# A change to a kernel

A Trainium2 kernel in raw Bass. Each change is traced through the code before it is run; then its result is given, and at the end why.

## The inputs

From the reference program:

~~~python
D_MODEL = 1024
BATCH = 1
SEQ = 256
DEPTH = 2
N_A = DEPTH // 2
N_B = DEPTH - N_A
D_FF = 2816
D_RNN = 1280
N_GATE_BLOCKS = 5
GATE_BW = D_RNN // N_GATE_BLOCKS
CONV_WIDTH = 4
LRU_C = 8.0
N_HEADS = 16
HEAD_DIM = D_MODEL // N_HEADS
DILATION_PAIRS = ((128, 1), (512, 4), (2048, 16))
N_GROUPS = len(DILATION_PAIRS)
DEEPNORM_ALPHA = float((2 * DEPTH) ** 0.25)
DEEPNORM_BETA = float((8 * DEPTH) ** -0.25)
LN_EPS = 1e-5
NEG_INF = -1e30
N_META = 16
CHUNK = 128
PAD = (-N_META) % CHUNK
RET_HEADS = 4
RET_DK = 48
RET_DV = 96
RET_QK = RET_HEADS * RET_DK
RET_W = RET_HEADS * RET_DV
POOL_WINDOWS = (2, 4, 8, 16)
POOL_GROUP = 64
POOL_W = len(POOL_WINDOWS) * POOL_GROUP
FOX_HEADS = 6
FOX_DH = 64
FOX_W = FOX_HEADS * FOX_DH
D_MIX = RET_W + POOL_W + FOX_W
IN_SPLITS = (RET_QK, RET_QK, RET_W, RET_W, POOL_W, FOX_W, FOX_W, FOX_W, FOX_HEADS)
D_IN = sum(IN_SPLITS)
D_FF_2 = -(-8 * D_MODEL // (3 * 256)) * 256
ROPE_BASE = 10000.0
NEG_INF_2 = -1e30
def setup_inputs(seed=0):
    out = dict(first_inputs(seed))
    for name, value in second_inputs(seed + 1).items():
        if name != "x":
            out[name + "_2"] = value
    return out
def setup_inputs(seed=0):
    import zlib
    import numpy as np
    out = dict(_drawn_inputs(seed))
    spreads = {}
    factors = {'rg_conv_b': 5.294,
     'rg_gate_b': 8.0,
     'ln_emb_g_2': 5.212,
     'ln_emb_b_2': 5.05,
     'ret_gn_g_2': 8.0,
     'ln1_g_2': 3.87,
     'ln1_b_2': 3.765,
     'ln2_g_2': 4.111,
     'ln2_b_2': 3.903}
    for name, (base, spread) in spreads.items():
        noise = np.random.default_rng([zlib.crc32(name.encode()), seed]).standard_normal(out[name].shape)
        drawn = base * np.exp(spread * noise) if base else spread * noise
        out[name] = __import__('jax').numpy.asarray(drawn.astype(out[name].dtype))
    for name, factor in factors.items():
        out[name] = (out[name] * factor).astype(out[name].dtype)
    return out
~~~

## The kernel

This version passes the check below. Parts that the changes do not touch are left out, as marked.

~~~python
import numpy as np
import concourse.bass as bass
from concourse import mybir
P = 128
D = 1024
KD = D // P
SEQ = 256
META = 16
TOK = SEQ + META
FF = 2816
KF = FF // P
HALF_F = KF // 2
# ... lines 13 to 46 left out
KEYS_ALL = sum(KEY_COLS)
FOX_COLS = tuple(a + n for a, n in zip(QT_AT, QT))
FOX_AT = (0, FOX_COLS[0], FOX_COLS[0] + FOX_COLS[1])
FOX_SCORES = sum(FOX_COLS)
# ... lines 51 to 88 left out
    for st in s:
        st.n0, st.u0 = n, u
# ... lines 91 to 96 left out
def build(nc, x_in, meta_in, par_in, con_in, bias_in, con2_in, poolw_in, weights, out):
# ... lines 98 to 131 left out
    sums = place("sums", [2, TOK])
# ... lines 133 to 188 left out
    rot = place("rot", [4, TOK])
    sqh = place("sqh", [2, TOK])
    assert cursor[0] <= hlo_at + KF * TOK * 4
    cursor[0] = hlo_at + 10 * TOK * 4
    vr_tok = place("vr_tok", [3, RET_HEADS * RET_DV])
    cursor[0] = hlo_at + 16 * TOK * 4
    sel_r = place("sel_r", [FOX_HEADS * P], fp32r)
    c_parts = place("c_parts", [TOK], fp32r)
    assert cursor[0] <= hlo_at + 20 * TOK * 4
    psum = nc.psum_tensor("psum", [P, 8, 512], fp32)
    ps = psum.__enter__()
    sems = []
    def sem(name):
        s = nc.semaphore(name)
        sems.append(s)
        return s.__enter__()
    x_landed = [sem(f"x_landed{i}") for i in range(2)]
    par_landed = sem("par_landed")
    inputs_in = sem("inputs_in")
    zeros = sem("zeros")
    bias_landed = sem("bias_landed")
    con2_landed = sem("con2_landed")
    raw_landed = [sem(f"raw_landed{i}") for i in range(SLOTS)]
    w_hi_done = sem("w_hi_done")
    w_lo_done = sem("w_lo_done")
    chunk_used = sem("chunk_used")
    acc_free = sem("acc_free")
    x_hi_done = sem("x_hi_done")
    x_ready = sem("x_ready")
    ax_done = sem("ax_done")
    gate_done = sem("gate_done")
    h_hi_done = sem("h_hi_done")
    h_ready = sem("h_ready")
    mean_done = sem("mean_done")
    shift_done = sem("shift_done")
# ... lines 224 to 229 stand in the diff
    msq_done = sem("msq_done")
    sq_done = sem("sq_done")
    var_ready = sem("var_ready")
    std_done = sem("std_done")
    rstd_done = sem("rstd_done")
    spread = sem("spread")
    xn_done = sem("xn_done")
    y_done = sem("y_done")
    out_landed = sem("out_landed")
    dve_step = sem("dve_step")
    act_step = sem("act_step")
    ser_e = sem("ser_e")
    spc_done = sem("spc_done")
    u_raw = sem("u_raw")
    pad_zero = sem("pad_zero")
    conv_done = sem("conv_done")
    u_hi_done = sem("u_hi_done")
    u_ready = sem("u_ready")
    tanh_done = sem("tanh_done")
    iu_done = sem("iu_done")
    dec_done = sem("dec_done")
    a2_done = sem("a2_done")
    v_arg = sem("v_arg")
    v_root = sem("v_root")
    gelu_done = sem("gelu_done")
    rg_prod = sem("rg_prod")
    rg_hi = sem("rg_hi")
    rg_ready = sem("rg_ready")
    vT_done = sem("vT_done")
    v_copied = sem("v_copied")
    scored = sem("scored")
    biased = sem("biased")
    nmax_done = sem("nmax_done")
    probs = sem("probs")
    probs_ready = sem("probs_ready")
# ... lines 265 to 296 left out
    block = block_guard.__enter__()
# ... lines 298 to 303 left out
                for j in range(SLOTS):
                    body(i, j)
        else:
            full = start
        for s in range(SLOTS * full, count):
            body(s // SLOTS, s % SLOTS)
    def at(st, i, j):
        return SLOTS * i + (st.n0 + j), (st.n0 + j) % SLOTS, i + (st.n0 + j) // SLOTS
    def ahead(st, i, j):
        cols = st.cols
        if isinstance(i, int) and SLOTS * i + j + AHEAD >= st.chunks:
            if st.next is None:
                return None
            cols = st.next.cols
        return *at(st, i, j + AHEAD), cols
    def early_split(st, i, j):
        return (st.name == "o" or st.name.startswith("mixo")) and isinstance(i, int) and SLOTS * i + j < 2
    norms = [("out0", SEQ, "x"), ("rg_out", SEQ, "x"), ("out1", SEQ, "x"), ("out2", SEQ, "x"),
             ("o", SEQ, "x"), ("out3", SEQ, "y"), ("emb", TOK, "x"), ("mixo0", TOK, "x"),
             ("out4", TOK, "x"), ("mixo1", SEQ, "x"), ("out5", SEQ, "y")]
    norm_no = {name: n for n, (name, _, _) in enumerate(norms)}
    version, versions = {"start": 0}, 1
    for name, _, kind in norms:
        if kind == "x":
            version[name] = versions
            versions += 1
    tok0 = lambda T: TOK - T
    x_of = {}
    now = "start"
    for st in stages:
        x_of[st.name] = version[now]
        if st.name in norm_no:
            now = st.name if st.name in version else "emb"
    tokens = {st.name: SEQ if st.n0 < by_name["mix0"].n0 or st.n0 > by_name["mix1"].n0 else TOK for st in stages}
    h_at = lambda st: META if st.name == "mixo1" else 0
# ... lines 339 to 344 stand in the diff
    @block.sync
    def _(sp):
        def load(st, i, j, first=False):
            n, slot, _ = at(st, i, j)
            if not first:
                sp.wait_ge(w_lo_done, n - SLOTS + 1)
            sp.dma_start(raw[slot][:, 0:st.cols], weights[st.name][SLOTS * i + j]).then_inc(raw_landed[slot], 16)
        for st in stages:
            start = 0
            if st.n0 == 0:
                for j in range(SLOTS):
                    load(st, 0, j, first=True)
                    if j < 2:
                        half = slice(KD // 2 * j, KD // 2 * (j + 1))
                        sp.dma_start(r[:, half, META:TOK], x_in[:, half, :]).then_inc(x_landed[j], 16)
                    if j == 1:
                        sp.dma_start(par[:, :], par_in).then_inc(par_landed, 16)
                sp.dma_start(con[:, :], con_in).then_inc(inputs_in, 16)
                sp.dma_start(r[:, :, 0:META], meta_in).then_inc(inputs_in, 16)
                start = 1
            if st.name == "in1":
                sp.wait_ge(rg_ready, len(H_PARTS))
                sp.dma_start(dist[:, :, :], bias_in).then_inc(bias_landed, 16)
            if st.name == "in3":
                sp.wait_ge(at_ready, PAIRS)
                for j in range(SLOTS):
                    load(st, 0, j)
                    part = slice(N_B * j // SLOTS, N_B * (j + 1) // SLOTS)
                    sp.dma_start(con2[:, part], con2_in[:, part]).then_inc(con2_landed, 16)
                sp.dma_start(poolw[:, :, :, ], poolw_in).then_inc(con2_landed, 16)
                start = 1
            full = st.chunks // SLOTS
            if full - start > 1:
                with sp.Fori(start, full) as i:
                    for j in range(SLOTS):
                        load(st, i, j)
            else:
                full = start
            for s in range(SLOTS * full, st.chunks):
                load(st, s // SLOTS, s % SLOTS)
        for k in range(KD):
            sp.wait_ge(y_done, KD + k + 1)
            sp.dma_start(out[:, k, :], r[:, k, META:TOK]).then_inc(out_landed, 16)
        sp.wait_ge(out_landed, 16 * KD)
    @block.tensor
    def _(pe):
        def products(slot, tile, hi, lo, bank, T, start, stop, rows=P):
            w = slice(tile * P, (tile + 1) * P)
            nc.tensor.matmul(acc(bank, T), whi[slot][0:rows, w], hi, start=start, stop=False)
            nc.tensor.matmul(acc(bank, T), whi[slot][0:rows, w], lo, start=False, stop=False)
            return nc.tensor.matmul(acc(bank, T), wlo[slot][0:rows, w], hi, start=False, stop=stop)
        def x_tile(k, T):
            return x_hi[:, k, tok0(T):TOK], x_lo[:, k, tok0(T):TOK]
        def from_x(st, i, j, bank, behind, arriving=False):
            T = tokens[st.name]
            n, slot, _ = at(st, i, j)
# ... lines 401 to 407 left out
        def first_chunks(st):
            T = tokens[st.name]
# ... lines 410 to 426 left out
        def from_h(st, i, j, tiles, ready=None, begun=None):
# ... lines 428 to 438 left out
        def h_products(st, i, j, k, start, stop):
            T = tokens[st.name]
            t = slice(h_at(st), h_at(st) + T)
# ... lines 442 to 448 left out
        def keep_warm(count):
            for _ in range(count):
                nc.tensor.matmul(acc(7, SEQ), h_hi[:, 0, 0:P], h_hi[:, 0, 0:SEQ], start=True, stop=True)
        def shift(st, i, j):
            if isinstance(i, int) and i == 0 and j == (2 if st.chunks == 2 * KD else 1):
                T = tokens[st.name]
                pe.wait_ge(inputs_in, 32)
                pe.wait_ge(acc_free, st.u0 + 1)
                nc.tensor.matmul(acc(7, T), ones_d, r[:, 0, tok0(T):TOK], start=True, stop=True).then_inc(shift_done, 1)
        def ffn(f):
            st = by_name[f"in{f}"]
            all_from_x(st, lambda i, j: 2 * i + (st.u0 + j // 2 - 1))
            so = by_name[f"out{f}"]
            T = tokens[so.name]
            def half(i, j):
                n, slot, _ = at(so, i, j)
                if j % 2 == 0:
                    pe.wait_ge(acc_free, 2 * i + (so.u0 + j // 2 - 1))
                pe.wait_ge(w_lo_done, n + 1)
                for t in range(HALF_F):
                    k = (j % 2) * HALF_F + t
                    if t == 0 or k >= KF - 2:
                        pe.wait_ge(h_ready, h_base[f] + (HALF_F if k == 0 else KF - 2 if t == 0 else k + 1))
                    last = products(slot, t, h_hi[:, k, 0:T], h_lo[:, k, 0:T], j // 2, T, k == 0, k == KF - 1)
                last.then_inc(chunk_used, 1)
                shift(so, i, j)
            steps(pe, so.chunks, half, start=1)
        def layer_norm(name):
            n = norm_no[name]
            T = norms[n][1]
            t = slice(tok0(T), TOK)
            starts = token_starts(T)
            started = []
            def means(tile, first=False, last=False):
                return nc.tensor.matmul(acc(4, T), ones_d, tile[:, t], start=first, stop=last)
            def token_means(tile, col, last=False):
                for m, c in enumerate(starts):
                    ins = nc.tensor.matmul(ps[:, 5, col + m:col + m + 1], tile[:, c:c + P], ones_d[:, 0:1],
                                           start=not started, stop=last and m == len(starts) - 1, skip_group_check=True)
# ... lines 488 to 494 stand in the diff
                ins.then_inc(mean_done, 1)
                pe.wait_ge(emb_squares, 1)
                ins = token_means(sums[:, 1, :], 4, True)
            else:
                pe.wait_ge(sums_done, norm_stages.index(name) + 1)
                means(sums[:, 0, :], first=True)
                token_means(sums[:, 0, :], 0)
                token_means(sums[:, 1, :], 4)
                pe.wait_ge(acc_free, by_name[name].u0 + by_name[name].units)
                means(r[:, KD - 1, :], last=True).then_inc(mean_done, 1)
                token_means(r[:, KD - 1, :], 0)
                pe.wait_ge(sq_done, KD * (n + 1))
                ins = token_means(sq[:, KD - 1, :], 4, True)
            ins.then_inc(stat_done, 1)
            keep_warm(6)
            pe.wait_ge(rstd_done, n + 1)
            for m, c in enumerate(starts):
                ins = nc.tensor.matmul(ps[:, 6, c - starts[0]:c - starts[0] + P], rstd_t[:, m:m + 1].broadcast_to([P, P]),
                                       ident, start=True, stop=True)
            ins.then_inc(spread, 1)
            keep_warm(12)
        def recurrent():
            st, so = by_name["rg"], by_name["rg_out"]
            pe.wait_ge(acc_free, st.u0)
            first_chunks(st)
            dense = [s for s, (kind, _) in enumerate(RG_ORDER) if kind != "gate"]
            for s in range(FIRST, st.chunks):
                kind, b = RG_ORDER[s]
                i, j = s // SLOTS, s % SLOTS
                if kind != "gate":
                    c = dense.index(s)
                    from_x(st, i, j, c % 4, st.u0 + (dense[c - 4] + 1 if c >= 4 else 0))
                    continue
                n, slot, _ = at(st, i, j)
                pe.wait_ge(w_lo_done, n + 1)
                if b:
                    pe.wait_ge(acc_free, st.u0 + RG_ORDER.index(("gate", b - 1)) + 1)
# ... lines 532 to 542 left out
            def ready(k):
                for n, (first, _) in enumerate(H_PARTS):
# ... lines 545 to 556 left out
        def attention():
# ... lines 558 to 565 left out
            def scores(a):
                hp, rows = a // 2, slice(HD * (a % 2), HD * (a % 2 + 1))
# ... lines 568 to 582 left out
            def values(a):
# ... lines 584 to 588 left out
                col = slice(HD * a, HD * (a + 1))
# ... lines 590 to 624 left out
        def hybrid(l):
# ... lines 626 to 634 left out
            def token_tiles(t):
                return slice(QT_AT[t], QT_AT[t] + QT[t])
            score_bank = lambda h: 2 if h % 2 == 0 else 6
            def fox_scores(h):
                rows = slice(HD * (h % 2), HD * (h % 2 + 1))
# ... lines 640 to 649 left out
                for q, (bank, c) in enumerate(((b, 0), (b, FOX_AT[1]), (b + 1, 0))):
# ... lines 651 to 653 left out
                    parts = slice(LOGIT_ROW, LOGIT_ROW + LOGIT_ROWS)
# ... lines 655 to 671 left out
            def fox_values(h):
# ... lines 673 to 675 left out
                by_values(o, vf_tok, slice(HD * h, HD * (h + 1)), pT_fox[:, h % 2, :]).then_inc(pv_done, 1)
# ... lines 677 to 684 left out
            def ret_scores(h):
                n = RET_HEADS * l + h
                rows = slice(32 * h, 32 * h + 32)
# ... lines 688 to 697 left out
            def ret_values(h):
# ... lines 699 to 703 left out
                by_values(o, vr_tok, slice(RET_DV * h, RET_DV * (h + 1)), s_fox[:, h % 2, 0:KEYS_ALL]).then_inc(ret_o, 1)
# ... lines 705 to 717 left out
            def pool_products():
                pe.wait_ge(pool_done, l + 1)
                pe.wait_ge(ret_std, l + 1)
                for m in range(2):
                    last = nc.tensor.matmul(acc(2 + m, TOK), poolw[:, l, m, :], w_b[:, m, POOL_PAD:], start=True, stop=True)
# ... lines 723 to 755 left out
                    transposes(vf, 3, ((4, 0), (5, 0), (1, 0))).then_inc(vt2_done, 1)
                else:
                    fox_values(h - 1)
                if h == 0:
                    fox_scores(2)
                begin_output(own_tiles[2 * h:2 * h + 2])
                if h == 0:
                    pe.wait_ge(vt2_copied, 2 * l + 2)
                fox_transposed(h)
                if h == FOX_HEADS - 2:
                    pe.wait_ge(at_ready, PAIRS + 3 * l + 1)
                    begin_output([(j, MIX_K - 3) for j in range(2)])
            pe.wait_ge(at_ready, PAIRS + 3 * l + 2)
            begin_output([(j, MIX_K - 2) for j in range(2)])
            fox_values(FOX_HEADS - 1)
            ready = lambda k: pe.wait_ge(at_ready, PAIRS + 3 * l + k - (MIX_K - 3) + 1)
            steps(pe, so.chunks, lambda i, j: from_h(so, i, j, MIX_K, ready=ready, begun=early))
        pe.wait_ge(zeros, 1)
        for _ in range(8):
            nc.tensor.matmul(acc(7, SEQ), sums[:, 0, 0:P], sums[:, 0, 0:SEQ], start=True, stop=True)
        ffn(0)
        layer_norm("out0")
        recurrent()
        layer_norm("rg_out")
        ffn(1)
        layer_norm("out1")
        keys_values()
        ffn(2)
        layer_norm("out2")
        attention()
        layer_norm("o")
        ffn(3)
        layer_norm("out3")
        layer_norm("emb")
        for l in range(LAYERS_2):
            hybrid(l)
# ... lines 792 to 797 stand in the diff
        def link(ins):
            own[0] += 1
            ins.then_inc(act_step, 1)
            act.wait_ge(act_step, own[0])
        def round_chunk(n, slot, rnd, cols, count=1):
            act.wait_ge(raw_landed[slot], 16 * rnd + 16)
            if not isinstance(n, int) or n >= SLOTS:
                act.wait_ge(chunk_used, n - SLOTS + 1)
            nc.scalar.activation(whi[slot][:, 0:cols], raw[slot][:, 0:cols], ACT.Copy).then_inc(w_hi_done, count)
        def next_chunk(st, i, j, count=1):
            a = ahead(st, i, j)
            if a:
                round_chunk(*a, count)
        def round_ahead(st, i, j, count=1):
            if early_split(st, i, j):
                return
            if st.name in behind_norm and isinstance(i, int) and i == 0:
                if j < 2:
                    next_chunk(st, i, j + 2)
                n, t = last_norm
                for k in range((0, 0, 2, 5)[j], (0, 2, 5, KD)[j]):
                    nc.scalar.activation(ax[:, k, t], r[:, k, t], ACT.Identity, scale=ALPHA,
                                         bias=ab[:, KD * n + k:KD * n + k + 1]).then_inc(ax_done, 1)
            else:
                next_chunk(st, i, j, count)
        last_norm = []
        def before_norm(st):
            nc.scalar.activation(spare[:, :], eps[:, :], ACT.Sqrt)
            if st.next:
                round_chunk(*ahead(st.next, 0, 0))
        def start():
            round_chunk(0, 0, 0, stages[0].cols)
            for k in range(KD):
                act.wait_ge(x_landed[k // (KD // 2)], 16)
                nc.scalar.activation(x_hi[:, k, META:TOK], r[:, k, META:TOK], ACT.Copy).then_inc(x_hi_done, 1)
                if k == 1:
                    round_chunk(1, 1, 0, stages[0].cols)
            act.wait_ge(par_landed, 16)
            nc.scalar.activation(ab[:, :], par[:, C_B:C_B + N_LN * KD], ACT.Copy, scale=ALPHA)
            link(nc.scalar.activation(lser[:, 0, :], par[:, C_LAM:C_LAM + KR], ACT.Abs))
            nc.scalar.activation(lser[:, 1, :], lser[:, 0, :], ACT.Exp, scale=-1.0).then_inc(ser_e, 1)
        def first_ax(half):
            for k in range(KD // 2 * half, KD // 2 * (half + 1)):
                nc.scalar.activation(ax[:, k, META:TOK], r[:, k, META:TOK], ACT.Copy, scale=ALPHA).then_inc(ax_done, 1)
        def ffn(f):
            st = by_name[f"in{f}"]
            T = tokens[st.name]
            def step(i, j):
# ... lines 846 to 848 left out
                if j % 2 == 0:
                    p = 2 * i + j // 2
                    act.wait_ge(chunk_used, SLOTS * i + (st.n0 + j + 1))
                    act.wait_ge(acc_free, 2 * i + (st.u0 + j // 2 - 1))
                    nc.scalar.activation(sgate[:, j // 2, 0:T], acc(j, T), ACT.Silu).then_inc(gate_done, 1)
            steps(act, st.chunks, step, start=1)
            so = by_name[f"out{f}"]
            def out_step(i, j):
                round_ahead(so, i, j)
                if j % 2:
                    if isinstance(i, int) and SLOTS * i + j == so.chunks - 1:
                        before_norm(so)
                    square(so, 2 * i, j // 2)
            steps(act, so.chunks, out_step, start=1)
        def square(st, i, j):
            T = tokens[st.name]
            t = slice(tok0(T), TOK)
            if isinstance(i, int) and i + j == 0:
                return
            if isinstance(i, int) and i + j == 1:
                act.wait_ge(shifted, norm_stages.index(st.name) + 1)
                nc.scalar.activation(sq[:, 0, t], r[:, 0, t], ACT.Square).then_inc(sq_done, 1)
            act.wait_ge(acc_free, i + (st.u0 + j + 1))
            nc.scalar.activation(sq[:, i + j, t], r[:, i + j, t], ACT.Square).then_inc(sq_done, 1)
        def squares(st):
            def step(i, j):
                m = SLOTS * i + j
                round_ahead(st, i, j)
                if m == st.chunks - 1:
                    before_norm(st)
                if m:
                    square(st, 0, m - 1)
            steps(act, st.chunks, step)
            square(st, 0, st.chunks - 1)
        def layer_norm(name):
            n = norm_no[name]
            _, T, kind = norms[n]
            t = slice(tok0(T), TOK)
# ... lines 887 to 894 stand in the diff
            else:
                ns = norm_stages.index(name)
                nc.scalar.activation(msq[:, 0:nt], ps[:, 5, 0:nt], ACT.Square).then_inc(msq_done, 1)
                act.wait_ge(var_ready, ns + 1)
                nc.scalar.activation(std_t[:, 0:nt], var_t[:, 0:nt], ACT.Sqrt, bias=eps[:, 0:1]).then_inc(std_done, 1)
            nxt = None if name == "out3" else by_name["out3" if name == "emb" else name].next
            if nxt:
                round_chunk(*ahead(nxt, 0, 1))
            b = lambda k: par[:, C_B + KD * n + k:C_B + KD * n + k + 1]
            for k in range(KD):
                act.wait_ge(xn_done, KD * n + k + 1)
                if kind == "x":
                    nc.scalar.activation(x_hi[:, k, t], r[:, k, t], ACT.Identity, bias=b(k)).then_inc(x_hi_done, 1)
                else:
                    nc.scalar.activation(r[:, k, t], r[:, k, t], ACT.Identity, bias=b(k)).then_inc(y_done, 1)
            last_norm[:] = n, t
        def recurrent():
            st = by_name["rg"]
            col = lambda c, k: par[:, c + k:c + k + 1]
            def round_u(m):
                act.wait_ge(conv_done, m + 1)
                nc.scalar.activation(h_hi[:, KR + m, 0:SEQ], uc[:, m, :], ACT.Copy).then_inc(u_hi_done, 1)
            def tanh(m):
                nc.scalar.activation(tnh[:, m, :], dec[:, m, :], ACT.Tanh, scale=spc[:, m:m + 1]).then_inc(tanh_done, 1)
            def decay(m):
                act.wait_ge(tanh_done, m + 1)
                nc.scalar.activation(dec[:, m, :], dec[:, m, :], ACT.Exp, scale=nspc[:, m:m + 1]).then_inc(dec_done, 1)
            def decay_squared(half):
                act.wait_ge(dec_done, 5 * half + 5)
                if half:
                    act.wait_ge(v_arg, 1)
                nc.scalar.activation(a2[:, :, :], dec[:, 5 * half:5 * half + 5, :], ACT.Square).then_inc(a2_done, 1)
            def root(half):
                c = slice(5 * half, 5 * half + 5)
                act.wait_ge(v_arg, half + 1)
                nc.scalar.activation(tnh[:, c, :], tnh[:, c, :], ACT.Sqrt).then_inc(v_root, 1)
            def gelu(part):
                first, end = H_PARTS[part]
                act.wait_ge(acc_free, st.u0 + RG_ORDER.index(("y", end - 1)) + 1)
                nc.scalar.activation(ybr[:, first:end, :], ybr[:, first:end, :], ACT.Gelu_apprx_tanh).then_inc(gelu_done, 1)
            def round_result(part):
                first, end = H_PARTS[part]
                act.wait_ge(rg_prod, part + 1)
                nc.scalar.activation(h_hi[:, first:end, 0:SEQ], dec[:, first:end, :], ACT.Copy).then_inc(rg_hi, 1)
            act.wait_ge(pad_zero, 1)
            for s, (kind, m) in enumerate(RG_ORDER):
# ... lines 941 to 964 left out
                if kind == "u":
                    bank = acc((m % 4), SEQ)
                    if m >= 2:
                        act.wait_ge(conv_done, m - 1)
                    nc.scalar.activation(upad[:, m % 2, CONV - 1:], bank, ACT.Copy).then_inc(u_raw, 1)
                    nc.scalar.activation(uc[:, m, :], bank, ACT.Identity, scale=col(C_CW, (CONV - 1) * KR + m),
                                         bias=col(C_CB, m)).then_inc(acc_free, 1)
                elif kind == "gate":
                    for d in range(2):
                        nc.scalar.activation(dec[:, 2 * m + d, :], acc(4 + d, SEQ), ACT.Sigmoid, bias=col(C_GB, 2 * m + d))
                    for d in range(2):
                        last = nc.scalar.activation(ybr[:, 2 * m + d, :], acc(6 + d, SEQ), ACT.Sigmoid,
                                                    bias=col(C_GB, KR + 2 * m + d))
                    last.then_inc(acc_free, 1)
                else:
                    act.wait_ge(iu_done, m // 2 + 1)
                    nc.scalar.activation(ybr[:, m, :], acc((KR + m) % 4, SEQ), ACT.Copy).then_inc(acc_free, 1)
# ... lines 982 to 985 left out
        def keys_values():
            st = by_name["kv"]
            for s in range(2 * KD):
# ... lines 989 to 991 left out
                nc.scalar.activation(dst, acc(s % SLOTS, SEQ), ACT.Copy).then_inc(acc_free, 1)
            act.wait_ge(vT_done, 1)
            for t in range(2):
                for half in range(2):
                    nc.scalar.activation(v_tok[:, t, 512 * half:512 * half + 512], ps[:, 4 + 2 * t + half, :],
                                         ACT.Copy).then_inc(v_copied, 1)
        def attention():
            st = by_name["q"]
            def query(s):
# ... lines 1001 to 1005 left out
                nc.scalar.activation(qT[:, hp % 2, s % GROUPS, :], acc(two_banks(s), SEQ), ACT.Copy,
# ... lines 1007 to 1014 left out
            def copy_transposed(a):
# ... lines 1016 to 1018 left out
                nc.scalar.activation(pT[:, a % 2, :], ps[:, 5, 0:SCORES], ACT.Copy).then_inc(pT_copied, 1)
            def round_output(hp):
                act.wait_ge(pv_done, 2 * hp + 2)
                nc.scalar.activation(h_hi[:, hp, 0:SEQ], acc(6 + hp % 2, SEQ), ACT.Copy).then_inc(at_hi, 1)
# ... lines 1023 to 1045 left out
        def hybrid(l):
            st = by_name[f"mix{l}"]
            f0 = FOX_HEADS * l
            lr = slice(LOGIT_ROW, LOGIT_ROW + LOGIT_ROWS)
            def tile(s):
                src = acc(two_banks(s), TOK)
# ... lines 1052 to 1073 left out
                nc.scalar.activation(dst, src, ACT.Copy, scale=scale).then_inc(acc_free, 1)
# ... lines 1075 to 1081 left out
            def copy_transposed(h):
# ... lines 1083 to 1085 left out
                for k in range(3):
                    c = slice(KEY_AT[k], KEY_AT[k] + KEY_COLS[k])
                    last = nc.scalar.activation(pT_fox[0:QT[k], h % 2, c], ps[0:QT[k], 4, c], ACT.Copy)
                last.then_inc(pT_copied, 1)
            def round_output(hp):
                act.wait_ge(pv_done, HEADS + f0 + 2 * hp + 2)
                nc.scalar.activation(h_hi[:, RET_HEADS + 2 + hp, :], acc(5, TOK), ACT.Copy).then_inc(at_hi, 1)
            def copy_values(n, dst, banks):
                cols = FOX_W
                act.wait_ge(vt2_done, 2 * l + n + 1)
                for t in range(3):
                    last = nc.scalar.activation(dst[0:QT[t], t, 0:cols], ps[0:QT[t], banks[t], 0:cols], ACT.Copy)
                last.then_inc(vt2_copied, 1)
            out_bank = (4, 5, 6, 7)
            hd = slice(0, RET_DV)
            for s in range(WIN_TILES):
# ... lines 1102 to 1106 left out
                if 3 <= n < 3 + RET_HEADS:
                    h = n - 3
                    act.wait_ge(ret_o, RET_HEADS * l + h + 1)
                    nc.scalar.activation(osb[hd, h, :], ps[hd, out_bank[h], 0:TOK], ACT.Copy).then_inc(ret_osb, 1)
# ... lines 1111 to 1119 left out
                if n == 7:
                    act.wait_ge(ret_s, RET_HEADS * (l + 1))
                    nc.scalar.activation(sel_r[lr, :], con2[lr, B_SEL:B_SEL + FOX_HEADS * P], ACT.Copy).then_inc(sel_done, 1)
# ... lines 1123 to 1126 left out
                if n == 12:
                    act.wait_ge(pool_mm, l + 1)
                    for m in range(2):
                        nc.scalar.activation(h_hi[:, RET_HEADS + m, :], acc(2 + m, TOK), ACT.Copy,
# ... lines 1131 to 1158 left out
        layer_norm("out3")
        layer_norm("emb")
# ... lines 1161 to 1165 left out
    @block.vector
    def _(dve):
# ... lines 1168 to 1174 left out
        def rest_of_chunk(n, slot, rnd, cols):
            dve.wait_ge(w_hi_done, n + 1)
            V.tensor_tensor(wlo[slot][:, 0:cols], raw[slot][:, 0:cols], f(whi[slot][:, 0:cols]),
                            ALU.subtract).then_inc(w_lo_done, 1)
# ... lines 1179 to 1199 left out
        def start():
            V.memset(sums[:, :, :], 0.0).then_inc(zeros, 1)
# ... lines 1202 to 1204 left out
            for k in range(KD):
                dve.wait_ge(x_hi_done, k + 1)
                V.tensor_tensor(x_lo[:, k, META:TOK], r[:, k, META:TOK], f(x_hi[:, k, META:TOK]),
                                ALU.subtract).then_inc(x_ready, 1)
# ... lines 1209 to 1212 left out
            dve.wait_ge(ser_e, 1)
            for n in ((0,), (1, 2), (3, 4), (5,))[part]:
                log1p(n, lser[:, 1, :], s, s2, p)
            if part == 3:
                link(V.scalar_tensor_tensor(s, p, 1.0, s, ALU.add, ALU.mult))
                link(V.tensor_scalar(s2, par[:, C_LAM:C_LAM + KR], -1.0, 0.0, ALU.mult, ALU.max))
                link(V.scalar_tensor_tensor(s, s, 2.0, s2, ALU.mult, ALU.add))
                link(V.tensor_scalar(nspc[:, :], s, -8.0, None, ALU.mult))
                V.tensor_scalar(spc[:, :], s, 8.0, None, ALU.mult).then_inc(spc_done, 1)
        def ffn(fn):
            st = by_name[f"in{fn}"]
            T = tokens[st.name]
            h0 = h_base[fn]
            def step(i, j):
                rest_ahead(st, i, j)
                if fn == 0 and isinstance(i, int) and i:
                    parameters(j)
                if j % 2:
                    b = j // 2
                    p = 2 * i + b
                    dve.wait_ge(chunk_used, SLOTS * i + (st.n0 + j + 1))
                    dve.wait_ge(gate_done, 2 * i + (KF * fn + b + 1))
                    V.tensor_tensor(prod[:, b, 0:T], sgate[:, b, 0:T], acc(j, T), ALU.mult).then_inc(acc_free, 1)
                    dve.wait_ge(acc_free, 2 * i + (st.u0 + b + 1))
                    V.tensor_copy(h_hi[:, p, 0:T], prod[:, b, 0:T]).then_inc(h_hi_done, 1)
                    dve.wait_ge(h_hi_done, 2 * i + (h0 + b + 1))
                    V.tensor_tensor(h_lo[:, p, 0:T], prod[:, b, 0:T], f(h_hi[:, p, 0:T]),
                                    ALU.subtract).then_inc(h_ready, 1)
            steps(dve, st.chunks, step, start=1)
            so = by_name[f"out{fn}"]
            new_sums(so)
            def out_step(i, j):
                rest_ahead(so, i, j)
                if j % 2:
                    add_tile(so, 2 * i, j // 2, j // 2, SLOTS * i + (so.n0 + j + 1), 0.5 if fn < 4 else 1.0)
# ... lines 1248 to 1253 stand in the diff
            t = slice(tok0(T), TOK)
            m = i + j
            first = isinstance(i, int) and m == 0
            last = isinstance(i, int) and m == KD - 1
            def less_shift(tile, signal):
                return V.scalar_tensor_tensor(tile, acc(7, T), float(-KD), tile, ALU.mult, ALU.add).then_inc(signal, 1)
            def add_square(late):
                dve.wait_ge(sq_done, i + (KD * norm_no[st.name] + j - late + 1))
                return V.tensor_tensor(sums[:, 1, t], sums[:, 1, t], sq[:, i + (j - late), t], ALU.add)
            if isinstance(i, int) and m == 1:
                dve.wait_ge(shift_done, norm_stages.index(st.name) + 1)
                less_shift(r[:, 0, t], shifted)
                dve.wait_ge(shifted, norm_stages.index(st.name) + 1)
                V.tensor_tensor(sums[:, 0, t], sums[:, 0, t], r[:, 0, t], ALU.add)
            if not first:
                less_shift(ax[:, m, t], ax_shifted)
                dve.wait_ge(ax_shifted, i + ((KD - 1) * norm_stages.index(st.name) + j))
            if last:
                link(add_square(2))
                add_square(1).then_inc(sums_done, 1)
            elif not first and not (isinstance(i, int) and m == 1):
                add_square(2)
            if last and st.next:
                rest_of_chunk(*ahead(st.next, 0, 0))
            dve.wait_ge(chunk_used, chunks_used)
            V.scalar_tensor_tensor(r[:, m, t], acc(bank, T), scale, ax[:, m, t], ALU.mult, ALU.add).then_inc(acc_free, 1)
            if not first and not last:
                dve.wait_ge(acc_free, i + (st.u0 + j + 1))
                V.tensor_tensor(sums[:, 0, t], sums[:, 0, t], r[:, m, t], ALU.add)
        def add_to_ax(st):
            new_sums(st)
            def step(i, j):
                rest_ahead(st, i, j)
                add_tile(st, SLOTS * i, j, j, SLOTS * i + (st.n0 + j + 1), 1.0)
            steps(dve, st.chunks, step)
        def layer_norm(name):
            n = norm_no[name]
            _, T, kind = norms[n]
# ... lines 1292 to 1298 stand in the diff
                for k in range(0, KD, 2):
                    centre(k)
                for k in range(2, KD, 2):
                    dve.wait_ge(sq_done, KD * n + k + 2)
                    link(V.tensor_tensor(sq[:, 0:2, :], sq[:, 0:2, :], sq[:, k:k + 2, :], ALU.add))
                V.tensor_tensor(sums[:, 1, :], sq[:, 0, :], sq[:, 1, :], ALU.add).then_inc(emb_squares, 1)
            else:
                centre(0)
                ns = norm_stages.index(name)
                dve.wait_ge(msq_done, ns + 1)
                V.tensor_tensor(var_t[:, 0:nt], ps[:, 5, 4:4 + nt], msq[:, 0:nt], ALU.subtract).then_inc(var_ready, 1)
# ... lines 1310 to 1325 stand in the diff
                if k and kind == "x":
                    c = C_B + KD * n + k - 1
                    dve.wait_ge(x_hi_done, KD * v + k)
                    V.scalar_tensor_tensor(x_lo[:, k - 1, t], r[:, k - 1, t], par[:, c:c + 1], f(x_hi[:, k - 1, t]),
                                           ALU.add, ALU.subtract).then_inc(x_ready, 1)
            if name != "out3":
                nxt = by_name["out3" if name == "emb" else name].next
                if nxt:
                    rest_of_chunk(*ahead(nxt, 0, 1))
        def recurrent():
            st = by_name["rg"]
            V.memset(upad[:, :, 0:CONV - 1], 0.0).then_inc(pad_zero, 1)
            def rest_of_u(m):
                dve.wait_ge(u_hi_done, m + 1)
                V.tensor_tensor(h_lo[:, KR + m, 0:SEQ], uc[:, m, :], f(h_hi[:, KR + m, 0:SEQ]), ALU.subtract).then_inc(u_ready, 1)
            def convolve(m):
                dve.wait_ge(u_raw, m + 1)
                dve.wait_ge(acc_free, st.u0 + RG_ORDER.index(("u", m)) + 1)
                for j in range(CONV - 1):
                    ins = V.scalar_tensor_tensor(uc[:, m, :], upad[:, m % 2, j:j + SEQ],
                                                 par[:, C_CW + j * KR + m:C_CW + j * KR + m + 1], uc[:, m, :], ALU.mult, ALU.add)
                    if j < CONV - 2:
                        link(ins)
                ins.then_inc(conv_done, 1)
            def gate_input(b):
                dve.wait_ge(acc_free, st.u0 + RG_ORDER.index(("gate", b)) + 1)
                c = slice(2 * b, 2 * b + 2)
                V.tensor_tensor(uc[:, c, :], uc[:, c, :], ybr[:, c, :], ALU.mult).then_inc(iu_done, 1)
            def root_argument(half):
                c = slice(5 * half, 5 * half + 5)
                dve.wait_ge(a2_done, half + 1)
                V.scalar_tensor_tensor(tnh[:, c, :], a2[:, :, :], 1.0, tnh[:, c, :], ALU.add, ALU.mult).then_inc(v_arg, 1)
            def scan(half):
                c = slice(5 * half, 5 * half + 5)
                dve.wait_ge(v_root, half + 1)
                link(V.tensor_tensor(uc[:, c, :], uc[:, c, :], tnh[:, c, :], ALU.mult))
# ... lines 1362 to 1364 left out
            def product(part):
                c = slice(*H_PARTS[part])
# ... lines 1367 to 1369 left out
            def rest_of_result(part):
                first, end = H_PARTS[part]
                dve.wait_ge(rg_hi, part + 1)
                V.tensor_tensor(h_lo[:, first:end, 0:SEQ], dec[:, first:end, :], f(h_hi[:, first:end, 0:SEQ]),
                                ALU.subtract).then_inc(rg_ready, 1)
            for s, (kind, m) in enumerate(RG_ORDER):
                if (kind, m) in RG_VECTOR:
# ... lines 1377 to 1380 left out
                    V.tensor_tensor(wlo[slot][:, 0:cols], raw[slot][:, 0:cols], f(whi[slot][:, 0:cols]),
                                    ALU.subtract).then_inc(w_lo_done, 1)
# ... lines 1383 to 1409 left out
        def attention():
# ... lines 1411 to 1433 left out
            def rest_of_output(hp):
                dve.wait_ge(at_hi, hp + 1)
                V.tensor_tensor(h_lo[:, hp, 0:SEQ], acc(6 + hp % 2, SEQ), f(h_hi[:, hp, 0:SEQ]), ALU.subtract).then_inc(at_ready, 1)
# ... lines 1437 to 1457 left out
        def hybrid(l):
            st = by_name[f"mix{l}"]
            f0 = FOX_HEADS * l
            lr = slice(LOGIT_ROW, LOGIT_ROW + LOGIT_ROWS)
# ... lines 1462 to 1506 left out
            def rest_of_output(hp):
                dve.wait_ge(at_hi, PAIRS + 3 * l + hp + 1)
                k = RET_HEADS + 2 + hp
                V.tensor_tensor(h_lo[:, k, :], acc(5, TOK), f(h_hi[:, k, :]), ALU.subtract).then_inc(at_ready, 1)
            def rotate(which):
# ... lines 1512 to 1514 left out
                for half, (p, q, op) in enumerate(((cos, sin, ALU.subtract), (sin, cos, ALU.add))):
# ... lines 1516 to 1520 left out
            def pool(part):
                dve.wait_ge(acc_free, st.u0 + FOX0)
                end = POOL_PAD + TOK
                both = slice(0, 2)
                tok = slice(POOL_PAD, end)
                if part == 1:
                    cnt = con2[:, B_CNT:B_CNT + 2 * TOK].rearrange("p (m t) -> p m t", m=2)
                    link(V.tensor_tensor(w_b[:, :, tok], w_b[:, :, tok], cnt, ALU.mult))
                    V.tensor_tensor(w_b[:, :, tok], w_b[:, :, tok], up[:, :, tok], ALU.subtract).then_inc(pool_done, 1)
# ... lines 1530 to 1539 left out
            def decay(h):
# ... lines 1541 to 1545 left out
                for k in range(3):
                    at = slice(KEY_AT[k], KEY_AT[k] + KEY_COLS[k])
# ... lines 1548 to 1551 left out
            hd = slice(0, RET_DV)
            def centre(h):
                dve.wait_ge(ret_mean, RET_HEADS * l + h + 1)
                V.tensor_tensor(osb[hd, h, :], osb[hd, h, :], ps[hd, out_bank[h], 0:TOK], ALU.subtract).then_inc(ret_xc, 1)
            def gated(h):
# ... lines 1557 to 1564 left out
                V.tensor_tensor(h_lo[hd, h, :], osb[hd, h, :], f(h_hi[hd, h, :]), ALU.subtract).then_inc(ret_ready, 1)
            for s in range(WIN_TILES):
# ... lines 1567 to 1577 left out
                if 4 <= n < 4 + RET_HEADS:
                    centre(n - 4)
# ... lines 1580 to 1584 left out
                if n == 12:
                    for m in range(2):
                        dve.wait_ge(pool_hi, 2 * l + m + 1)
                        V.scalar_tensor_tensor(h_lo[:, RET_HEADS + m, :], acc(2 + m, TOK),
                                               par[:, C_PS + 2 * l + m:C_PS + 2 * l + m + 1], f(h_hi[:, RET_HEADS + m, :]),
                                               ALU.mult, ALU.subtract).then_inc(pool_ready, 1)
# ... lines 1591 to 1616 left out
        layer_norm("out3")
        layer_norm("emb")
# ... lines 1619 to 1628 left out
def constants():
# ... lines 1630 to 1667 left out
    for n, w in enumerate(POOL_WINDOWS):
        rows = slice(64 * (n % 2), 64 * (n % 2) + 64)
# ... lines 1670 to 1699 left out
def kernel(**inputs):
# ... lines 1701 to 1740 left out
    for l in range(LAYERS_2):
        for n in range(len(POOL_WINDOWS)):
            s = slice(64 * (n % 2), 64 * (n % 2) + 64)
# ... lines 1744 to 1756 left out
~~~

## The check

Each version is built for the chip and then run in the instruction-level simulator with its race detector on. The run must end, and the outputs must be finite and agree with the reference within bounds. A version can fail by a data race, a semaphore race, a deadlock, NaN or inf, wrong values, a read of memory that it has not written, or a refusal by the build. The simulator fills memory that was never written with NaN and refuses most reads of bytes that still belong to an earlier tile.

## Change 1, to the kernel above

~~~diff
--- before.py
+++ after.py
@@ -224,6 +224,8 @@
     shifted = sem("shifted")
     ax_shifted = sem("ax_shifted")
     xc_done = sem("xc_done")
+    mean_copied = sem("mean_copied")
+    far_centred = sem("far_centred")
     emb_squares = sem("emb_squares")
     sums_done = sem("sums_done")
     stat_done = sem("stat_done")
@@ -339,6 +341,7 @@
     token_starts = lambda T: [tok0(T) + min(t * P, T - P) for t in range(-(-T // P))]
     two_banks = lambda s: s % 2
     norm_stages = [x[0] for x in norms if x[0] != "emb"]
+    centred = lambda n: sum(4 if x[0] == "emb" else 2 for x in norms[:n])
     behind_norm = {a.next.name for a in stages if a.name in norm_no and a.next}
     acc = lambda bank, T: ps[:, bank, 0:T]
     h_base = [KF * f for f in range(6)]
@@ -488,7 +491,8 @@
                     started.append(1)
                 return ins
             if name == "emb":
-                pe.wait_ge(xc_done, 4 * n)
+                pe.wait_ge(xc_done, centred(n))
+                pe.wait_ge(mean_copied, norm_stages.index("out3") + 1)
                 for k in range(KD):
                     pe.wait_ge(y_done, k + 1)
                     ins = means(r[:, k, :], k == 0, k == KD - 1)
@@ -792,6 +796,16 @@
             layer_norm(f"mixo{l}")
             ffn(4 + l)
             layer_norm(f"out{4 + l}")
+    @block.gpsimd
+    def _(pool):
+        for name in norm_stages:
+            T = norms[norm_no[name]][1]
+            t = slice(tok0(T), TOK)
+            mean = sums[:, 0, t].unsqueeze(1).broadcast_to([P, 2, T])
+            pool.wait_ge(mean_copied, norm_stages.index(name) + 1)
+            pool.wait_ge(stat_done, norm_no[name] + 1)
+            for k in (4, 6):
+                nc.gpsimd.tensor_tensor(r[:, k:k + 2, t], r[:, k:k + 2, t], mean, ALU.subtract).then_inc(far_centred, 1)
     @block.scalar
     def _(act):
         own = [0]
@@ -887,8 +901,11 @@
             nt = len(token_starts(T))
             if name == "emb":
                 for k in range(KD):
-                    act.wait_ge(xc_done, 4 * n + k // 2 + 1)
+                    act.wait_ge(xc_done, centred(n) + k // 2 + 1)
                     nc.scalar.activation(sq[:, k, :], r[:, k, :], ACT.Square).then_inc(sq_done, 1)
+            if name != "emb":
+                act.wait_ge(xc_done, centred(n) + 1)
+                nc.scalar.activation(sums[:, 0, t], acc(4, T), ACT.Copy).then_inc(mean_copied, 1)
             act.wait_ge(stat_done, n + 1)
             if name == "emb":
                 nc.scalar.activation(std_t[:, 0:nt], ps[:, 5, 4:4 + nt], ACT.Sqrt, bias=eps[:, 0:1]).then_inc(std_done, 1)
@@ -1248,6 +1265,7 @@
             steps(dve, so.chunks, out_step, start=1)
         def new_sums(st):
             dve.wait_ge(ax_done, KD * (x_of[st.name] + 1))
+            dve.wait_ge(far_centred, 2 * norm_stages.index(st.name))
             link(V.memset(sums[:, :, :], 0.0))
         def add_tile(st, i, j, bank, chunks_used, scale):
             T = tokens[st.name]
@@ -1292,7 +1310,8 @@
             t = slice(tok0(T), TOK)
             nt = len(token_starts(T))
             def centre(k):
-                mean = acc(4, T).unsqueeze(1).broadcast_to([P, 2, T])
+                mean = acc(4, T) if k == 0 or name == "emb" else sums[:, 0, t]
+                mean = mean.unsqueeze(1).broadcast_to([P, 2, T])
                 V.tensor_tensor(r[:, k:k + 2, t], r[:, k:k + 2, t], mean, ALU.subtract).then_inc(xc_done, 1)
             dve.wait_ge(mean_done, n + 1)
             if name == "emb":
@@ -1310,16 +1329,14 @@
             dve.wait_ge(std_done, n + 1)
             V.reciprocal(rstd_t[:, 0:nt], std_t[:, 0:nt]).then_inc(rstd_done, 1)
             if name != "emb":
+                dve.wait_ge(mean_copied, norm_stages.index(name) + 1)
                 centre(2)
-                centre(4)
             dve.wait_ge(spread, n + 1)
-            dve.wait_ge(xc_done, 4 * n + 3)
+            dve.wait_ge(xc_done, centred(n + 1))
             v = version.get(name, 0)
             for k in range(KD + 1):
-                if k == 2 and name != "emb":
-                    centre(6)
-                if k == 6:
-                    dve.wait_ge(xc_done, 4 * n + 4)
+                if k in (4, 6) and name != "emb":
+                    dve.wait_ge(far_centred, 2 * norm_stages.index(name) + k // 2 - 1)
                 if k < KD:
                     V.scalar_tensor_tensor(r[:, k, t], r[:, k, t], par[:, C_G + KD * n + k:C_G + KD * n + k + 1],
                                            acc(6, T), ALU.mult, ALU.mult).then_inc(xn_done, 1)
~~~

### Trace

1. The diff, hunk by hunk.
 - Two new semaphores, `mean_copied` and `far_centred`.
 - `centred(n)`: the running `xc_done` count before norm `n`, 2 per ordinary norm and 4 for `emb`.
 - PE, `emb` branch: waits `xc_done` at `centred(n)` and also `mean_copied`, before writing bank 4.
 - New gpsimd program: per ordinary norm, subtracts `sums[:, 0, t]` from `r` tiles 4..7 and increments `far_centred` twice.
 - ACT `layer_norm`: `emb` counts rebased; ordinary norms copy bank 4 into `sums[:, 0, t]`.
 - DVE `new_sums`: waits `far_centred` before its memset of `sums`.
 - DVE `centre`: bank 4 for `k == 0` or `emb`, else `sums[:, 0, t]`.
 - DVE `layer_norm`: waits `mean_copied`, drops `centre(4)` and `centre(6)`, rebases `xc_done`, waits `far_centred` at `k` 4 and 6.

2. Counts first. The `norms` indices are out0 0, rg_out 1, out1 2, out2 3, o 4, out3 5, emb 6, mixo0 7, out4 8, mixo1 9, out5 10. `norm_stages` drops emb, so out3 is 5, mixo0 6 and out5 9. An ordinary norm now runs `centre(0)` and `centre(2)`: 2 increments. `emb` runs `range(0, KD, 2)`: 4. Thus `centred(0)` = 0, `centred(5)` = 10, `centred(6)` = 12, `centred(7)` = 16, `centred(11)` = 24. The DVE wait `centred(n + 1)` is 2 for out0, 12 for out3, 16 for emb, 24 for out5, each equal to the increments DVE has already issued. The ACT wait `centred(n) + 1` is 1 for out0, 11 for out3, 17 for mixo0: the `centre(0)` of that norm each time. In emb, `centred(6) + k // 2 + 1` runs 13 to 16. All agree.

3. Can the waits form a cycle? In out0: PE increments `mean_done` to 1 on the last `means`, then waits `sq_done` and increments `stat_done`. DVE takes `mean_done`, runs `centre(0)` (`xc_done` 1), then waits `msq_done`. ACT takes `xc_done` 1, copies (`mean_copied` 1), takes `stat_done`, writes `msq`. DVE computes `var_t`; ACT signals `std_done`; DVE signals `rstd_done`, takes `mean_copied` 1 and runs `centre(2)`. Pool needs only `mean_copied` 1 and `stat_done` 1, neither depending on later DVE work. Does `stat_done` depend on the new copy? It needs `sq_done` of 8, whose squares ACT issues in its stage steps, before `layer_norm`. No cycle appears.

4. Middle and last trips. At mixo0 the pool waits `mean_copied` 7 and `stat_done` 8; PE adds one `stat_done` per norm, emb included, so 8 is mixo0. DVE waits `far_centred` 12 + 1 at `k` = 4 and 12 + 2 at `k` = 6. Six earlier ordinary norms gave 12, so these are exactly the two increments of this trip. Out5 ends at 20, its waits being 19 and 20. In emb the `k in (4, 6)` wait is skipped, since DVE centred all tiles and waited `xc_done` 16.

5. Does the ACT write of `sums[:, 0, t]` overtake readers on PE? PE issues `means(sums[:, 0, :], first=True)`, `token_means(sums[:, 0, :], 0)`, then `token_means(sums[:, 1, :], 4)`, and only later `means(r[:, KD - 1, :], last=True).then_inc(mean_done, 1)`. The Trainium skill's TensorE page says matmuls start and end in program order, so `mean_done` covers every read of row 0. DVE waits `mean_done` before `centre(0)`, and ACT waits for that `centre(0)`. After `mean_done`, PE touches `r[:, KD - 1]`, `sq`, `rstd_t` and the warm-up operand, not `sums` row 0. The read is ahead of the write.

6. Earlier DVE writers of row 0: the last addition from `r` is at `m` = 6, issued before the `m` = 7 pass, whose `add_square(1)` signals `sums_done`. PE waits `sums_done` before reading row 0, and ACT's write follows through `mean_done` and `xc_done`. Ordered by the same chain as PE's read.

7. Bank 4 collisions. The skill's PSUM page makes even two reads of one bank by ACT and DVE a collision. DVE's `centre(0)` reads bank 4; ACT's copy waits for its completion. `centre(2)` now takes `sums[:, 0, t]`, since the branch tests `k == 0 or name == "emb"`. So no second DVE read of bank 4 occurs in an ordinary norm. PE meanwhile writes banks 5, 7 and 6.

8. Does PE write bank 4 again too soon? For out3 to emb, PE waits `xc_done` 12 and `mean_copied` 6 (index 5 + 1), so both `centre(0)` and ACT's copy are over before `means` into bank 4. For other norms the next work needs the new `x`. `x_ready` comes from DVE after its `mean_copied` wait, and any use that follows `x_ready` is ordered. The exact waits in `first_chunks` (lines 410 to 426) are left out; a product from `x` cannot be formed correctly without that data.

9. Pool's access to `r` tiles 4..7. Writers: `add_tile` on DVE; PE waits `acc_free` for all of the stage's units before `means(r[:, KD - 1, :])`, and `stat_done` follows. Readers: ACT's squares, including `sq[:, 7]`; PE waits `sq_done` at `KD * (n + 1)` before the last `token_means`, which carries `stat_done`. PE's own read of `r[:, 7]` comes before that too. So `stat_done` covers the squares and token sums, and the pool cannot subtract the mean from a tile still to be squared. DVE's `centre(2)` writes tiles 2 and 3 only: disjoint.

10. DVE then scales tile 4 after `far_centred` 2·ns + 1, tile 5 on the same count, tiles 6 and 7 after 2·ns + 2. Could the second pool instruction finish first? The skill's GPSIMD page describes strict FIFO per core and completion only when all eight cores are done, so the second cannot complete before the first. The page also warns that consecutive Pool instructions are no barrier between cores; here neither reads the other's output, and each core keeps its own partitions.

11. Reuse of `sums`. `new_sums` waits `far_centred` at `2 * norm_stages.index(st.name)`: 0 for out0, 2 for rg_out, 12 for mixo0, 18 for out5. Each counts every ordinary norm before, so pool reads of row 0 end before the memset. DVE's own `centre(2)` read was waited through `xc_done`. In emb, DVE writes only `sums[:, 1, :]`; pool reads row 0, so out3's trip cannot clash, and `y_done` on tiles 4 to 7 follows `far_centred` anyway.

12. Operand legality. The pool reads `r` and `sums`, both SBUF, never PSUM. The broadcast `[P, 2, T]` has a free-dimension repeat, and `r[:, k:k + 2, t]` has the same shape; T is 256 or 272, with `t` of matching length. `sums[:, 0, t]` is written at every norm over the same `t` before reading, so nothing unwritten is read. ACT reads PSUM and writes SBUF, allowed. DVE's two SBUF inputs both start at partition 0. No buffer grows; two semaphores are added, with 256 in the chip. The total is not printed in full.

13. Values: the copied mean is the fp32 content of bank 4, with scale 1 and no bias. Each tile is centred exactly once: 0-1 and 2-3 by DVE, 4-5 and 6-7 by pool. No tile is missed in emb.

14. Remaining risk: a left-out line that still waits on `xc_done` with the old count of 4 per norm would hang; no printed line does. The riskiest new access is the pool's in-place write of `r[:, 6:8]` against ACT's last square, closed by `pool.wait_ge(stat_done, norm_no[name] + 1)`. No fault has been found; the forecast is a pass.

Verdict before the run: it passes the check (chance of passing: 88 in 100).

### Result

The version passed the check.

## Why change 1 passed

A near version failed with a data race:

~~~text
PsumBankConflict: PSUM bank conflict (core 0): Activation READ(psum) and the earlier DVE READ(psum) both use PSUM bank 4, partitions 0-31, and nothing orders them: the earlier instruction is DVE instruction #188 and engine Activation is only synchronized with DVE instructions through #187.
Prior Instruction I-13905 : DVE TensorTensor wait:S[mean_done]>=1 out=[dt.float32@r_64_set+16:[[2176, 128], [272, 2], [1, 256]]] in=[dt.float32@r_64_set+16:[[2176, 128], [272, 2], [1, 256]], dt.float32@psum_set+2048:[[4096, 128], [0, 2], [1, 256]]] op=AluOpType.subtract  update:S[xc_done]++1
[cut]
~~~

From that version to this one:

~~~diff
--- before.py
+++ after.py
@@ -804,5 +804,5 @@
             mean = sums[:, 0, t].unsqueeze(1).broadcast_to([P, 2, T])
             pool.wait_ge(mean_copied, norm_stages.index(name) + 1)
-            pool.wait_ge(sq_done, KD * (norm_no[name] + 1))
+            pool.wait_ge(stat_done, norm_no[name] + 1)
             for k in (4, 6):
                 nc.gpsimd.tensor_tensor(r[:, k:k + 2, t], r[:, k:k + 2, t], mean, ALU.subtract).then_inc(far_centred, 1)
@@ -905,5 +905,5 @@
                     nc.scalar.activation(sq[:, k, :], r[:, k, :], ACT.Square).then_inc(sq_done, 1)
             if name != "emb":
-                act.wait_ge(mean_done, n + 1)
+                act.wait_ge(xc_done, centred(n) + 1)
                 nc.scalar.activation(sums[:, 0, t], acc(4, T), ACT.Copy).then_inc(mean_copied, 1)
             act.wait_ge(stat_done, n + 1)
@@ -1311,5 +1311,6 @@
             nt = len(token_starts(T))
             def centre(k):
-                mean = acc(4, T).unsqueeze(1).broadcast_to([P, 2, T])
+                mean = acc(4, T) if k == 0 or name == "emb" else sums[:, 0, t]
+                mean = mean.unsqueeze(1).broadcast_to([P, 2, T])
                 V.tensor_tensor(r[:, k:k + 2, t], r[:, k:k + 2, t], mean, ALU.subtract).then_inc(xc_done, 1)
             dve.wait_ge(mean_done, n + 1)
@@ -1329,4 +1330,5 @@
             V.reciprocal(rstd_t[:, 0:nt], std_t[:, 0:nt]).then_inc(rstd_done, 1)
             if name != "emb":
+                dve.wait_ge(mean_copied, norm_stages.index(name) + 1)
                 centre(2)
             dve.wait_ge(spread, n + 1)
~~~

The easiest place to break was PSUM bank 4, which now has two readers on different engines in every ordinary norm. DVE's `centre(0)` reads `acc(4, T)`, and ACT's new copy into `sums[:, 0, t]` reads the same bank. Both become possible once PE raises `mean_done`.

The line that keeps it right is `act.wait_ge(xc_done, centred(n) + 1)`. For `out0` it waits for 1, which is the increment of `centre(0)`, so ACT reads after DVE has finished.

The near version had `act.wait_ge(mean_done, n + 1)` there. Its message names a DVE TensorTensor waiting on `S[mean_done]>=1`, reading from `psum_set+2048` and updating `xc_done`. Its `r` operand starts at offset 16, which is `META`, so it is tile 0: `centre(0)` of `out0`. The Activation read is likely the copy, since the message is cut before naming it. ACT was synchronized with DVE only through #187, and the DVE read was #188.

The rule is in the message and in the Trainium skill's PSUM page: two engines must not access one bank and quadrant at once, reads against reads included. The page measures this as a hardware error on trn2. The near version on a chip: not run.

In the passing version the later `centre(2)` takes `sums[:, 0, t]`, so it adds no bank 4 read.

The trace in hindsight. The forecast was right. Step 7 decided it: ACT's copy waits for `centre(0)`, so the two bank 4 reads cannot overlap, which the near version's message bears out.

Step 10 is loose in its source: the words "per-Q7 strict FIFO" stand on the TensorE page. The GPSIMD page says that a core starts the next instruction as soon as it finishes its share of the last, which comes to the same order, and gives completion when all eight cores are done. The conclusion stands.

Step 12 is false in "is written at every norm": the copy stands under `if name != "emb"`, so it runs in ten of the eleven norms. No reader in emb needs it. The step is also false in "with 256 in the chip": the count of 256 semaphores is per NeuronCore, and a chip has eight of those.

Step 8 rested on left-out lines in `first_chunks`, and step 14 left open a left-out `xc_done` wait with the old counts. The pass shows neither failing in the simulator.

To carry over. When a change adds a second engine's read of a PSUM bank and quadrant, check that one of the two reads waits for the other to finish and not only for the matmul that filled the bank.
